# Rotate an 8192 by 8192 fp32 matrix by 90 degrees

A Trainium2 kernel in Tile, and a series of changes to it. Each change is traced through the code, then its result is given.

The matrix is handled as 16 macro blocks of 1024 rows by 4096 columns, each loaded as 8 row tiles and stored as 8 outputs, one per 512-column group. VectorE writes the loaded tiles column-reversed, all into `ring` except one corner chunk that goes back into its landing buffer in every macro but the last, either plainly or with 32 by 32 quadrant transposes. Plain columns are transposed by TensorE into `ps` and evicted by ScalarE, while quadrant columns are placed by copies shared among VectorE, GpSimd and ScalarE; for the middle macros output 0 uses both ways. Loads go out on the ScalarE and Sync queues, stores on Sync, and the output buffers rotate by `out_buf`. Explicit semaphores order everything, and most macros are played from recorded operations in loops whose wait values must advance by constant steps.

## The reference

~~~python
import numpy as np
def setup_inputs():
    return {
        "x": np.random.randn(8192, 8192).astype(np.float32),
        "k": 1,
    }
def reference(x: np.ndarray, k: int) -> np.ndarray:
    return np.rot90(x, k)
import numpy as _np_drawn
_drawn = setup_inputs
def setup_inputs():
    _np_drawn.random.seed(146725708)
    return _drawn()
~~~

## The kernel

This version passes the check below.

~~~python
import copy
import concourse.bass as bass
import concourse.tile as tile
from concourse import mybir
P = 128
R = 1024
T = R // P
W = 4096
G = 4
J = W // (G * P)
CH = G * P
F = G * R
SLOTS = T * J - 1
Q = 32
BY_DVE = 3
BY_POOL = 7
LAST_DVE = 6
LAST_POOL = 6
LAST_PE = [0, 1, 3, 5, 7]
BY_PE = [0, 4]
EARLY = range(T + 2)
BOTH = EARLY[-4:]
END = T
H = 2
LAND = 2
OUTS = 3
LINE = 1024
START = [1, 0, 2, 1, 0, 2, 1, 0]
TURN = [[1, 2, 0, 1, 0, 2, 1, 0], [2, 1, 0, 2, 0, 1, 2, 0]]
TIGHT = 4
HEAD = 224
def whole_reads(nc):
    for fn in nc.m.functions:
        for block in fn.blocks:
            for n, ins in enumerate(block.instructions):
                if not isinstance(ins, mybir.InstDMACopy):
                    continue
                src = ins.ins[0]
                ap = [list(d) for d in src.ap]
                if len(ap) == 3 and ap[2][0] == 1 and ap[1][0] == ap[2][1]:
                    ap = [ap[0], [1, 1], [1, ap[1][1] * ap[2][1]]]
                    block.instructions[n] = copy.replace(
                        ins,
                        ins=[copy.replace(src, ap=ap)],
                        ant_dge_precooked=False,
                    )
class Rows:
    def __init__(self, x, top, few, cols):
        self.x, self.top, self.few, self.cols = x, top, few, cols
    def at(self, shift):
        if isinstance(shift, int):
            return self.x[self.top + shift : self.top + shift + P, self.cols][self.few, :]
        return self.x[bass.ds(self.top + shift, P), self.cols]
    def key(self):
        return (str(self.few), str(self.cols))
def key_of(v):
    if isinstance(v, bass.AP):
        return (v.tensor.name, v.offset, str(list(v.ap)))
    if isinstance(v, Rows):
        return v.key()
    return str(v)
class Op:
    def __init__(self, name, args, kwargs):
        self.name, self.args, self.kwargs, self.inc = name, args, kwargs, None
    def then_inc(self, sem, n=1):
        assert self.inc is None
        self.inc = (sem, n)
    def key(self):
        if self.name == "wait_ge":
            return (self.name, str(self.args[0]))
        named = sorted((k, key_of(v)) for k, v in self.kwargs.items())
        return (self.name, [key_of(v) for v in self.args], named, str(self.inc))
    def run(self, e, shift=0, value=None):
        if self.name == "wait_ge":
            e.wait_ge(self.args[0], self.args[1] if value is None else value)
            return
        kwargs = {k: v.at(shift) if isinstance(v, Rows) else v for k, v in self.kwargs.items()}
        i = getattr(e, self.name)(*self.args, **kwargs)
        if self.inc:
            i.then_inc(*self.inc)
class Program:
    def __init__(self):
        self.parts, self.now = {}, None
    def part(self, kk):
        self.now = self.parts.setdefault(kk, [])
    def __getattr__(self, name):
        def record(*args, **kwargs):
            op = Op(name, args, kwargs)
            self.now.append(op)
            return op
        return record
    def play(self, nc, e, first=None, times=0):
        span = range(first, first + 2 * times) if times else range(0)
        for kk, ops in self.parts.items():
            if kk not in span:
                for op in ops:
                    op.run(e)
            elif kk == first:
                self.loop(nc, e, first, times)
    def loop(self, nc, e, first, times):
        turns = [
            [op for kk in (first + 2 * i, first + 2 * i + 1) for op in self.parts[kk]]
            for i in range(times)
        ]
        for i, ops in enumerate(turns):
            assert len(ops) == len(turns[0]), (str(e.engine), i, len(ops), len(turns[0]))
            for a, b in zip(ops, turns[0]):
                assert a.key() == b.key(), (str(e.engine), i, a.key(), b.key())
        with nc.Fori(1, times + 1, engines=[e.engine]) as i:
            passed = nc.alloc_semaphore("passed") if e is nc.gpsimd else None
            waited = False
            for ops in zip(*turns):
                op = ops[0]
                if waited and op.name != "wait_ge" and passed is not None:
                    e.sem_inc(passed, 1)
                waited = op.name == "wait_ge"
                if op.name == "wait_ge":
                    n = [o.args[1] for o in ops]
                    step = n[1] - n[0]
                    assert n == [n[0] + k * step for k in range(times)]
                    assert n[0] > 0 and step >= 0
                    op.run(e, value=i * step + (n[0] - step) if step else n[0])
                    continue
                left = [v.top for o in ops for v in o.kwargs.values() if isinstance(v, Rows)]
                if left:
                    step = left[1] - left[0]
                    assert left == [left[0] + k * step for k in range(times)]
                    op.run(e, shift=i * step - step)
                else:
                    op.run(e)
def slot(kk, t, j):
    return t * J + j if kk % 2 == 0 else j * J + t
def kernel_body(tc: tile.TileContext, x: bass.AP, k: bass.AP, out: bass.AP):
    nc = tc.nc
    assert k == 1, f"only k=1 supported, got {k}"
    nc.at_finalize(whole_reads)
    N, M = x.shape
    dt = x.dtype
    macros = [(r0, c0) for r0 in range(0, N, R) for c0 in range(0, M, W)]
    KK = len(macros)
    n_out = KK * J
    n_load = KK * T
    assert T == J
    outs = [(kk, range(T), [j]) for kk in range(KK - 1) for j in range(J)]
    wide = T // END
    for t in range(0, T, END):
        outs.append((KK - 1, range(t, t + END), range(wide)))
    outs += [(KK - 1, range(T), [j]) for j in range(wide, J)]
    assert len(outs) == n_out
    outs = [(*o, [(j, g * P) for j in reversed(o[2]) for g in range(G)]) for o in outs]
    def by_pe(kk):
        if kk == 0:
            return list(range(J))
        if kk == KK - 1:
            return LAST_PE
        return BY_PE if kk < KK - 2 else [*range(0, J, 2), J - 1]
    def mixed(kk, j):
        return j == 0 and 0 < kk < KK - 1
    def whole(kk, t):
        return [j for j in by_pe(kk) if t == T - 1 or not mixed(kk, j)]
    def in_quadrants(kk, t, j):
        return j not in whole(kk, t)
    both = [mixed(kk, js[0]) for kk, _, js, _ in outs]
    moved = [in_quadrants(kk, 0, js[0]) for kk, _, js, _ in outs]
    FIRST = [n_out - J, n_out - J + 1]
    parts, evicted, seen = {}, {}, 0
    for n, (kk, ts, js, blocks) in enumerate(outs):
        if moved[n] and not both[n]:
            continue
        rows = len(ts) * P
        end = len(blocks) * rows
        ends = [F // H, F - CH, F] if kk < KK - 1 else [F // H, end]
        if kk < KK - 1 and js[0] == J - 1:
            ends = [F // H, F // H + rows, F]
        spans = [range(lo, hi, P) for lo, hi in zip([0, *ends], ends)]
        halves = [(i + (kk == KK - 1)) % H for i in range(len(spans))]
        order = [seen + i for i in range(len(spans))]
        if n in FIRST:
            tiles = [range(T // 2), range(T // 2, T)]
            if n == FIRST[0]:
                tiles = [range(T // 2), range(T // 2, T - 1), [T - 1]]
            spans = [[g * rows + t * P for g in range(G) for t in few] for few in tiles]
            halves = [1, 0, 0][: len(spans)]
            order = [seen, seen + 1, seen + 3] if n == FIRST[0] else [seen - 1, seen + 1]
        elif both[n]:
            spans = [[g * rows + (T - 1) * P for g in range(G)]]
        elif kk < KK - 1 and js[0] == 0:
            tiles = [range(T // 2), range(T // 2, T - 1), [T - 1]]
            spans = [[g * rows + t * P for g in range(G) for t in few] for few in tiles]
        parts[n] = []
        for span, h, k in zip(spans, halves, order):
            cols = [
                f
                for f in span
                if kk == KK - 1 or js[0] < J - 1 or ts[f % rows // P] < T - 1
            ]
            parts[n].append((k, h, tuple(cols)))
            evicted[k] = seen
            seen += 1
    def moved_until(n):
        return sum(moved[: n + 1])
    def turned_until(n):
        return sum(len(parts[i]) for i in range(n + 1) if i in parts)
    head = nc.alloc_sbuf_tensor("head", [P, HEAD], dt)
    ident, scratch = head[:, :P], head[:, P : P + 1]
    bufs = [nc.alloc_sbuf_tensor(f"buf{i}", [P, F], dt) for i in range(LAND + OUTS)]
    ring = nc.alloc_sbuf_tensor("ring", [P, SLOTS * CH], dt)
    for b in bufs:
        assert nc.lookup_mloc(b).addr % LINE == 0
    ps = [
        nc.alloc_psum_tensor(f"ps{h}", [P, F // H], mybir.dt.float32)
        for h in range(H)
    ]
    corner = ps[1][:, F // H - CH :]
    s_id = nc.alloc_semaphore("s_id")
    s_land = [nc.alloc_semaphore(f"s_land{i}") for i in range(LAND + OUTS)]
    s_store = [nc.alloc_semaphore(f"s_store{i}") for i in range(LAND + OUTS)]
    s_rev = nc.alloc_semaphore("s_rev")
    s_half = nc.alloc_semaphore("s_half")
    s_ev = nc.alloc_semaphore("s_ev")
    s_corner = nc.alloc_semaphore("s_corner")
    s_freed = nc.alloc_semaphore("s_freed")
    s_act = nc.alloc_semaphore("s_act")
    s_dve = nc.alloc_semaphore("s_dve")
    s_pool = nc.alloc_semaphore("s_pool")
    def load_buf(m):
        if m < T:
            return m % (LAND + OUTS)
        return LAND + 2 if m == T else (m - T - 1) % LAND
    def out_buf(n):
        e = n - (KK * J - J)
        if e < 0:
            return LAND + (START if n < J else TURN[n // J % 2])[n % J]
        ends = [load_buf(n_load - 2)]
        ends += [LAND + OUTS - 1, load_buf(n_load - 1)]
        ends += [LAND + i for i in reversed(range(OUTS - 1))]
        return ends[e % len(ends)]
    def once(e):
        seen = {}
        def wait(sem, n):
            if seen.get(sem, 0) < n:
                seen[sem] = n
                e.wait_ge(sem, n)
        return wait
    def room_for(wait, n):
        b = out_buf(n)
        stores = [i for i in range(n) if out_buf(i) == b]
        loads = [i for i in range(n_load) if load_buf(i) == b]
        if stores:
            wait(s_store[b], 16 * len(stores))
        elif loads:
            taken(wait, loads[-1])
    def tight(n):
        return J <= n < n_out - J and n % J == TIGHT
    def taken(wait, m):
        kk, t = divmod(m, T)
        wait(s_rev, max(rev[m, j] for j in range(J)))
        if t == T - 1 and kk < KK - 1:
            wait(s_corner, kk + 1)
    def strides(js, unit):
        for n in range(len(js), 0, -1):
            if len(js) % n:
                continue
            step = js[1] - js[0] if n > 1 else 1
            jump = js[n] - js[0] if n < len(js) else 0
            if js == [js[0] + i * jump + k * step for i in range(len(js) // n) for k in range(n)]:
                return [[jump * unit, len(js) // n]] * (n < len(js)) + [[step * unit, n]]
    def split(js):
        while js:
            n = max(n for n in range(1, len(js) + 1) if strides(js[:n], 1))
            yield js[:n]
            js = js[n:]
    pieces, rev = {}, {}
    done = 0
    for m in range(n_load):
        kk, t = divmod(m, T)
        here = whole(kk, t)
        rest = [j for j in range(J) if j not in here]
        if kk == KK - 1:
            got = [here, rest] if t < T - 1 else [here[:1], here[1:-1], rest, here[-1:]]
        elif t < T - 1:
            got = [here, rest]
        else:
            inner = [j for j in here if 0 < j < J - 1]
            got = [here[:1], [j for j in rest if j < J - 1], [J - 1], inner]
        got = [part for js in got for part in split(js)]
        pieces[m] = got
        for js in got:
            done += 1
            for j in js:
                rev[m, j] = done
    def at(v, first, dims):
        return bass.AP(
            tensor=v.tensor, offset=v[:, first : first + 1].offset, ap=[v.ap[0], *dims]
        )
    def landed(b, js):
        return at(bufs[b][:], (js[0] + 1) * CH - 1, [*strides(js, CH), [-1, CH]])
    def chunk(kk, t, js):
        if (kk, t, js[0]) == (KK - 1, T - 1, J - 1):
            return at(ring[:], 0, [[CH, 1], [1, CH]])
        places = [slot(kk, t, j) for j in js]
        assert max(places) < SLOTS
        return at(ring[:], places[0] * CH, [*strides(places, CH), [1, CH]])
    def moves(n, share):
        kk, ts, (j,), _ = outs[n]
        rows = len(ts) * P
        ends = (0, J - 1) if both[n] else (J - 1,)
        places = [slot(kk, t, j) for t in ts if t < T - 1 or j not in ends]
        ((step, tiles),) = strides(places, CH)
        for a, q in share:
            yield (
                at(
                    bufs[out_buf(n)][q * Q : q * Q + Q, :],
                    a * Q,
                    [[rows, G], [P, tiles], [1, Q]],
                ),
                at(
                    ring[a * Q : a * Q + Q, :],
                    places[0] * CH + q * Q,
                    [[P, G], [step, tiles], [1, Q]],
                ),
            )
    pairs = [(a, q) for a in range(P // Q) for q in range(P // Q)]
    def shares(n):
        d, g = (BY_DVE, BY_POOL) if n < n_out - J else (LAST_DVE, LAST_POOL)
        return pairs[:d], pairs[d : d + g], pairs[d + g :]
    def load(e, m, queue):
        r0, c0 = macros[m // T]
        b = load_buf(m)
        rows = slice(0, P)
        if m in BOTH:
            rows = slice(0 if queue is nc.scalar else 1, P, 2)
        r = r0 + m % T * P
        e.dma_start(
            out=bufs[b][rows, :], in_=Rows(x, r, rows, slice(c0, c0 + W))
        ).then_inc(s_land[b], 16)
    def queues(m):
        if m in BOTH:
            return [nc.scalar, nc.sync]
        return [nc.sync if m in EARLY and m % 2 else nc.scalar]
    def load_in_turn(e, m, queue):
        if queue not in queues(m):
            return
        last = [i for i in range(m) if load_buf(i) == load_buf(m)]
        taken(e.wait_ge, last[-1])
        load(e, m, queue)
    def landings(m):
        return 16 * sum(1 + (i in BOTH) for i in range(m + 1) if load_buf(i) == load_buf(m))
    def turned_in(n):
        kk, _, (j,), _ = outs[n]
        return rev[kk * T + T - 1 - (j == J - 1 or both[n]), j]
    with tc.tile_critical():
        for m in range(LAND + OUTS):
            for e in queues(m):
                program = Program()
                program.part(-1)
                load(program, m, e)
                program.play(nc, e)
    tc.close()
    tc.compile()
    def by_gpsimd(e):
        e.part(-1)
        e.memset(ident, 0.0).then_inc(s_id, 1)
        e.wait_ge(s_id, 1)
        e.affine_select(
            out=ident,
            in_=ident,
            compare_op=mybir.AluOpType.not_equal,
            fill=1.0,
            base=0,
            pattern=[[-1, P]],
            channel_multiplier=1,
        ).then_inc(s_id, 1)
        wait = once(e)
        for n, (kk, _, js, _) in enumerate(outs):
            e.part(kk)
            if moved[n]:
                room_for(wait, n)
                wait(s_rev, turned_in(n))
                share = shares(n)[1]
                for c, (to, of) in enumerate(moves(n, share)):
                    if c == len(share) - 1:
                        wait(s_act, moved_until(n))
                        wait(s_dve, moved_until(n))
                    i = e.tensor_copy(out=to, in_=of)
                i.then_inc(s_pool, 1)
    def by_sync(e):
        e.part(-1)
        wait = once(e)
        for m in EARLY[LAND + OUTS :]:
            load_in_turn(e, m, nc.sync)
        for n, (kk, ts, js, blocks) in enumerate(outs):
            r0, c0 = macros[kk]
            rows = len(ts) * P
            b = out_buf(n)
            if moved[n]:
                wait(s_pool, moved_until(n))
            if n in parts:
                wait(s_ev, turned_until(n))
            groups = len(blocks)
            top = M - c0 - js[0] * CH - groups * P
            left = r0 + ts[0] * P
            e.dma_start(
                out=out[top : top + groups * P, left : left + rows].rearrange(
                    "(g m) f -> m g f", m=P
                ),
                in_=bufs[b][:, : groups * rows].rearrange("m (g f) -> m g f", f=rows),
            ).then_inc(s_store[b], 16)
    def by_vector(e):
        wait = once(e)
        for m in range(n_load):
            kk, t = divmod(m, T)
            e.part(kk)
            b = load_buf(m)
            n = m - T
            if n >= 0 and moved[n]:
                room_for(wait, n)
                wait(s_rev, turned_in(n))
                for to, of in moves(n, shares(n)[0]):
                    i = e.tensor_copy(out=to, in_=of)
                i.then_inc(s_dve, 1)
            e.wait_ge(s_land[b], landings(m))
            if n >= 0:
                if moved[n]:
                    e.wait_ge(s_pool, moved_until(n))
                if n in parts:
                    e.wait_ge(s_half, turned_until(n))
            for js in pieces[m]:
                if (m, js[0]) == (n_load - 1, J - 1):
                    e.wait_ge(s_half, turned_until(KK * J - J))
                if kk < KK - 1 and (t, js[0]) == (T - 1, J - 1):
                    wait(s_rev, rev[m, 0])
                    e.tensor_copy(
                        out=at(bufs[b][:], 0, [[CH, 1], [1, CH]]), in_=landed(b, js)
                    ).then_inc(s_rev, 1)
                    continue
                turn = e.transpose if in_quadrants(kk, t, js[0]) else e.tensor_copy
                turn(out=chunk(kk, t, js), in_=landed(b, js)).then_inc(s_rev, 1)
        for n in range(n_out - J, n_out):
            if moved[n]:
                room_for(wait, n)
                wait(s_rev, turned_in(n))
                for to, of in moves(n, shares(n)[0]):
                    i = e.tensor_copy(out=to, in_=of)
                i.then_inc(s_dve, 1)
    def in_turn():
        for n in parts:
            if n == FIRST[0]:
                early, late = parts[n], parts[FIRST[1]]
                yield n, early[:2]
                yield FIRST[1], late[:1]
                yield n, early[2:]
                yield FIRST[1], late[1:]
            elif n != FIRST[1]:
                yield n, parts[n]
    def by_tensor(e):
        e.part(-1)
        wait = once(e)
        e.wait_ge(s_id, 2)
        used = {}
        for n, some in in_turn():
            kk, ts, js, blocks = outs[n]
            e.part(kk)
            rows = len(ts) * P
            order = [(part, f) for part in some for f in part[2]]
            if js[0] == 0 and kk < KK - 1:
                late = parts[n][-1]
                order.sort(key=lambda o: (o[0] == late, o[1] % rows, o[1]))
            last = dict(order)
            for part, f in order:
                _, h, cols = part
                j, off = blocks[f // rows]
                t = ts[f % rows // P]
                if kk < KK - 1 and js[0] == 0 and f == parts[n][-1][2][0]:
                    m = kk * T + T - 1
                    wait(s_rev, rev[m, J - 1])
                    wait(s_freed, kk)
                    for g in range(G):
                        i = e.transpose(
                            corner[:, g * P : g * P + P],
                            bufs[load_buf(m)][:, g * P : g * P + P],
                            ident,
                        )
                    i.then_inc(s_corner, 1)
                if n == KK * J - J and h:
                    wait(s_freed, KK - 1)
                if used.get(h, part) != part:
                    wait(s_ev, evicted[used[h][0]] + 1)
                wait(s_rev, rev[kk * T + t, j])
                if part == parts[n][0] and f == last[part] and n != FIRST[1] and not tight(n) and not both[n]:
                    room_for(wait, n)
                to = cols.index(f) * P
                i = e.transpose(
                    ps[h][:, to : to + P],
                    chunk(kk, t, [j])[:, 0, off : off + P],
                    ident,
                )
                if f == last[part]:
                    i.then_inc(s_half, 1)
                    used[h] = part
    def load_behind(n):
        kk, _, js, _ = outs[n]
        if both[n]:
            return len(shares(n)[2])
        if not moved[n]:
            return len(parts[n]) - 1 if js[0] == 0 and kk else 0
        return 3 if js[0] > 1 and n - 1 in parts else None
    def by_scalar(e):
        e.part(-1)
        wait = once(e)
        e.wait_ge(s_id, 2)
        e.copy(scratch, ident[:, :1])
        for m in EARLY[LAND + OUTS :]:
            load_in_turn(e, m, nc.scalar)
        for n, (kk, ts, js, blocks) in enumerate(outs):
            e.part(kk)
            rows = len(ts) * P
            b = out_buf(n)
            copies = list(moves(n, shares(n)[2])) if moved[n] else []
            steps = copies + parts.get(n, [])
            due = load_behind(n)
            due = len(steps) if due is None else due
            for i, step in enumerate(steps):
                if i == due:
                    load_behind_output(e, n)
                if i == 0:
                    if moved[n] or tight(n) or n == FIRST[1] or (kk < KK - 1 and js[0] == J - 1):
                        room_for(wait, n)
                if kk < KK - 1 and js[0] == J - 1 and i == (1 if copies else 0):
                    e.wait_ge(s_corner, kk + 1)
                    e.copy(
                        at(bufs[b][:], rows - P, [[rows, G], [1, P]]),
                        at(corner, 0, [[P, G], [1, P]]),
                    ).then_inc(s_freed, 1)
                if i < len(copies):
                    to, of = step
                    op = e.copy(to, of)
                    if i == len(copies) - 1:
                        op.then_inc(s_act, 1)
                    continue
                k, h, cols = step
                e.wait_ge(s_half, k + 1)
                run, deep = len(cols) * P, 1
                if cols[-1] - cols[0] >= run:
                    run = P * sum(f // rows == cols[0] // rows for f in cols)
                    deep = len(cols) * P // run
                e.copy(
                    at(bufs[b][:], cols[0], [[rows, deep], [1, run]]),
                    at(ps[h][:], 0, [[run, deep], [1, run]]),
                ).then_inc(s_ev, 1)
            if due == len(steps):
                load_behind_output(e, n)
    def load_behind_output(e, n):
        m = n + T + 1
        if m not in EARLY and m < n_load:
            load_in_turn(e, m, nc.scalar)
    for e, by, first, times in (
        (nc.sync, by_sync, None, 0),
        (nc.gpsimd, by_gpsimd, 1, 6),
        (nc.vector, by_vector, 2, 6),
        (nc.tensor, by_tensor, 2, 6),
        (nc.scalar, by_scalar, 1, 6),
    ):
        program = Program()
        by(program)
        program.play(nc, e, first, times)
    last = {out_buf(n): n for n in range(n_out)}
    for b in sorted(last, key=last.get):
        nc.sync.wait_ge(s_store[b], 16 * sum(out_buf(n) == b for n in range(n_out)))
_INS = ['x', 'k']
_OUTS = [((8192, 8192), 'float32')]
_NUMBERS = {'k': 1}
def kernel(**inputs):
    import numpy as _np
    import concourse.bacc as _bacc
    import concourse.tile as _tile
    from concourse import mybir as _mybir
    from concourse.bass_utils import run_bass_kernel_spmd as _run
    nc = _bacc.Bacc("TRN2", target_bir_lowering=False, num_devices=1)
    arrays, args = {}, []
    for name in _INS:
        if name in _NUMBERS:
            args.append(_NUMBERS[name])
            continue
        a = _np.ascontiguousarray(inputs[name])
        if a.dtype.kind in "iu":
            a = a.astype(_np.int64)
        arrays[f"in_{name}_dram"] = a
        args.append(nc.dram_tensor(f"in_{name}_dram", a.shape, _mybir.dt.from_np(a.dtype), kind="ExternalInput").ap())
    for i, (shape, dtype) in enumerate(_OUTS):
        dt = _mybir.dt.from_np(_np.dtype(dtype))
        args.append(nc.dram_tensor(f"out_{i}_dram", shape, dt, kind="ExternalOutput").ap())
    with _tile.TileContext(nc) as tc:
        kernel_body(tc, *args)
    r = _run(nc, [arrays], core_ids=[0])
    got = tuple(r.results[0][f"out_{i}_dram"] for i in range(len(_OUTS)))
    return got[0]
~~~

## The check

Each version is built for the chip and then run in the instruction-level simulator with its race detector on. The run must end, and the outputs must be finite and agree with the reference within bounds. A version can fail by a data race (a PSUM bank conflict among them), a semaphore race, a deadlock, NaN or inf, wrong values, a read of memory that it has not written, or a refusal by the build. The simulator fills memory that was never written with NaN and refuses most reads of bytes that still belong to an earlier tile. Tile gives a tile its slot at its first write; tiles of one tag take their slots in the order in which the code first writes them, while other ready work may be reordered; a deadlock over slots is found when the kernel is built.

## Change 1, to the kernel above

~~~diff
--- before.py
+++ after.py
@@ -28,6 +28,7 @@
 START = [1, 0, 2, 1, 0, 2, 1, 0]
 TURN = [[1, 2, 0, 1, 0, 2, 1, 0], [2, 1, 0, 2, 0, 1, 2, 0]]
 TIGHT = 4
+FILLS = 3
 HEAD = 224
 def whole_reads(nc):
     for fn in nc.m.functions:
@@ -156,12 +157,19 @@
         return BY_PE if kk < KK - 2 else [*range(0, J, 2), J - 1]
     def mixed(kk, j):
         return j == 0 and 0 < kk < KK - 1
+    def staged(kk, j):
+        return j == TIGHT and 0 < kk < KK - 2
     def whole(kk, t):
-        return [j for j in by_pe(kk) if t == T - 1 or not mixed(kk, j)]
+        return [
+            j for j in by_pe(kk) if t == T - 1 or not (mixed(kk, j) or staged(kk, j))
+        ]
     def in_quadrants(kk, t, j):
         return j not in whole(kk, t)
     both = [mixed(kk, js[0]) for kk, _, js, _ in outs]
-    moved = [in_quadrants(kk, 0, js[0]) for kk, _, js, _ in outs]
+    stage = [staged(kk, js[0]) for kk, _, js, _ in outs]
+    moved = [
+        in_quadrants(kk, 0, js[0]) and not staged(kk, js[0]) for kk, _, js, _ in outs
+    ]
     FIRST = [n_out - J, n_out - J + 1]
     parts, evicted, seen = {}, {}, 0
     for n, (kk, ts, js, blocks) in enumerate(outs):
@@ -182,7 +190,7 @@
             spans = [[g * rows + t * P for g in range(G) for t in few] for few in tiles]
             halves = [1, 0, 0][: len(spans)]
             order = [seen, seen + 1, seen + 3] if n == FIRST[0] else [seen - 1, seen + 1]
-        elif both[n]:
+        elif both[n] or stage[n]:
             spans = [[g * rows + (T - 1) * P for g in range(G)]]
         elif kk < KK - 1 and js[0] == 0:
             tiles = [range(T // 2), range(T // 2, T - 1), [T - 1]]
@@ -207,10 +215,8 @@
     ring = nc.alloc_sbuf_tensor("ring", [P, SLOTS * CH], dt)
     for b in bufs:
         assert nc.lookup_mloc(b).addr % LINE == 0
-    ps = [
-        nc.alloc_psum_tensor(f"ps{h}", [P, F // H], mybir.dt.float32)
-        for h in range(H)
-    ]
+    psum = nc.alloc_psum_tensor("psum", [P, F], mybir.dt.float32)
+    ps = [psum[:, h * F // H : (h + 1) * F // H] for h in range(H)]
     corner = ps[1][:, F // H - CH :]
     s_id = nc.alloc_semaphore("s_id")
     s_land = [nc.alloc_semaphore(f"s_land{i}") for i in range(LAND + OUTS)]
@@ -218,6 +224,8 @@
     s_rev = nc.alloc_semaphore("s_rev")
     s_half = nc.alloc_semaphore("s_half")
     s_ev = nc.alloc_semaphore("s_ev")
+    s_fill = nc.alloc_semaphore("s_fill")
+    s_stage = nc.alloc_semaphore("s_stage")
     s_corner = nc.alloc_semaphore("s_corner")
     s_freed = nc.alloc_semaphore("s_freed")
     s_act = nc.alloc_semaphore("s_act")
@@ -314,6 +322,22 @@
                     a * Q,
                     [[rows, G], [P, tiles], [1, Q]],
                 ),
+                at(
+                    ring[a * Q : a * Q + Q, :],
+                    places[0] * CH + q * Q,
+                    [[P, G], [step, tiles], [1, Q]],
+                ),
+            )
+    UP = (T - 1) * P
+    def staged_until(n):
+        return sum(stage[: n + 1])
+    def fills(n):
+        kk, _, (j,), _ = outs[n]
+        places = [slot(kk, t, j) for t in range(T - 1)]
+        ((step, tiles),) = strides(places, CH)
+        for a, q in pairs:
+            yield (
+                at(psum[q * Q : q * Q + Q, :], a * Q, [[UP, G], [P, tiles], [1, Q]]),
                 at(
                     ring[a * Q : a * Q + Q, :],
                     places[0] * CH + q * Q,
@@ -423,6 +447,8 @@
             if n >= 0:
                 if moved[n]:
                     e.wait_ge(s_pool, moved_until(n))
+                if stage[n]:
+                    e.wait_ge(s_fill, staged_until(n))
                 if n in parts:
                     e.wait_ge(s_half, turned_until(n))
             for js in pieces[m]:
@@ -484,7 +510,9 @@
                     i.then_inc(s_corner, 1)
                 if n == KK * J - J and h:
                     wait(s_freed, KK - 1)
-                if used.get(h, part) != part:
+                if stage[n]:
+                    wait(s_stage, staged_until(n))
+                elif used.get(h, part) != part:
                     wait(s_ev, evicted[used[h][0]] + 1)
                 wait(s_rev, rev[kk * T + t, j])
                 if part == parts[n][0] and f == last[part] and n != FIRST[1] and not tight(n) and not both[n]:
@@ -498,6 +526,8 @@
                 if f == last[part]:
                     i.then_inc(s_half, 1)
                     used[h] = part
+                    if stage[n]:
+                        used[1] = part
     def load_behind(n):
         kk, _, js, _ = outs[n]
         if both[n]:
@@ -520,12 +550,16 @@
             steps = copies + parts.get(n, [])
             due = load_behind(n)
             due = len(steps) if due is None else due
+            if stage[n]:
+                fill(e, wait, n, range(3 * FILLS, len(pairs)))
             for i, step in enumerate(steps):
                 if i == due:
                     load_behind_output(e, n)
                 if i == 0:
                     if moved[n] or tight(n) or n == FIRST[1] or (kk < KK - 1 and js[0] == J - 1):
                         room_for(wait, n)
+                    if stage[n]:
+                        evict_stage(e, b, rows)
                 if kk < KK - 1 and js[0] == J - 1 and i == (1 if copies else 0):
                     e.wait_ge(s_corner, kk + 1)
                     e.copy(
@@ -546,10 +580,28 @@
                     deep = len(cols) * P // run
                 e.copy(
                     at(bufs[b][:], cols[0], [[rows, deep], [1, run]]),
-                    at(ps[h][:], 0, [[run, deep], [1, run]]),
+                    at(ps[h], 0, [[run, deep], [1, run]]),
                 ).then_inc(s_ev, 1)
             if due == len(steps):
                 load_behind_output(e, n)
+            for i in range(1, 4):
+                if n + i < n_out and stage[n + i]:
+                    fill(e, wait, n + i, range((3 - i) * FILLS, (4 - i) * FILLS))
+    def fill(e, wait, n, some):
+        wait(s_rev, rev[outs[n][0] * T + T - 2, TIGHT])
+        every = list(fills(n))
+        for i in some:
+            op = e.copy(*every[i])
+            if i == len(every) - 1:
+                op.then_inc(s_fill, 1)
+    def evict_stage(e, b, rows):
+        for g in range(0, G, 2):
+            op = e.copy(
+                at(bufs[b][:], g * rows, [[rows, 2], [1, UP]]),
+                at(psum[:], g * UP, [[UP, 2], [1, UP]]),
+            )
+            if g == 0:
+                op.then_inc(s_stage, 1)
     def load_behind_output(e, n):
         m = n + T + 1
         if m not in EARLY and m < n_load:
~~~

This change has ScalarE gather the first seven tiles of the `TIGHT` column of middle macros into `psum` with `fill`, and copy them out with `evict_stage`, instead of transposing them on TensorE. Two things are to be checked: whether each `fill` write to `psum` is ordered after the earlier reads of those columns, and whether `evict_stage` reads `psum` only once the `fill` writes it needs have completed.

At output 8 (macro 1, `j` = 0) ScalarE makes six quadrant copies, the sixth incrementing `s_act`, issues load 17, then evicts `ps[0]` columns 0 to 511, raising `s_ev` to 25. After output 9 it calls `fill` for output 12, entries 0 to 2, which write across `psum` columns 0 to 3583. `fill` waits only on `s_rev`. The furthest count ScalarE holds comes from load 18, whose `taken` names load 16. There `by_vector` waited for `s_pool` 1, which carries the sixth copy, and `s_half` 25, which only lets the eviction begin. Nothing ScalarE waits for carries `s_ev` 25, so the write is unordered with that read. Output 9's six copies stand between them on ScalarE's queue, but queue order is not a wait, and the race detector asks for one.

At output 12 `evict_stage` follows entries 9 to 15. Entry 15 increments `s_fill`, for which `by_vector` alone waits. ScalarE reads its own writes with no wait for them, a second fault, met later because entries 0 to 2 are issued three outputs earlier.

Verdict: it fails with a data race.

Result: the version failed with a data race.

~~~text
RaceCondition: Single-core race (core 0)
WRITE(psum) without proper synchronization with prior op READ(psum) which is Activation instruction #48, but this WRITE is only synchronized with Activation instructions through #46.
Prior Instruction I-2017 : ACT TensorCopy wait:S[s_half]>=R[Activation_tmp_2014] out=[dt.float32@buf4_set+896:[[4096, 128], [1024, 4], [1, 128]]] in=[dt.float32@psum_set:[[4096, 128], [1, 512]]]  update:S[s_ev]++1
Current Instruction I-2040 : ACT TensorCopy wait:S[s_rev]>=R[Activation_tmp_2037] out=[dt.float32@psum_set:[[4096, 32], [128, 28], [1, 32]]] in=[dt.float32@ring_set+16384:[[32256, 32], [128, 4], [512, 7], [1, 32]]] 
~~~

## Change 2, to the kernel above

~~~diff
--- before.py
+++ after.py
@@ -395,7 +395,7 @@
             b = out_buf(n)
             if moved[n]:
                 wait(s_pool, moved_until(n))
-            if n in parts:
+            else:
                 wait(s_ev, turned_until(n))
             groups = len(blocks)
             top = M - c0 - js[0] * CH - groups * P
@@ -423,7 +423,7 @@
             if n >= 0:
                 if moved[n]:
                     e.wait_ge(s_pool, moved_until(n))
-                if n in parts:
+                else:
                     e.wait_ge(s_half, turned_until(n))
             for js in pieces[m]:
                 if (m, js[0]) == (n_load - 1, J - 1):
~~~

This change makes the waits on `s_ev` in `by_sync` and on `s_half` in `by_vector` apply only to outputs that are not `moved`. Two things are to be checked: whether the store of an output in `both` starts only after ScalarE has evicted its last tile into the buffer, and whether `by_vector` overwrites that output's `ring` chunks only after TensorE has read them.

Outputs in `both` (`j` = 0 of macros 1 to 14) are `moved` and also in `parts`, so an `else` after `if moved[n]` skips them. For output 8, `by_sync` is left with `wait(s_pool, moved_until(n))`, count 1. GpSimd gives that count after `s_act` 1 and `s_dve` 1. ScalarE's `steps` are `copies + parts.get(n, [])`: the sixth copy increments `s_act`, and the eviction of the last tile comes after it, writing columns 896 to 1023 of each 1024 in `buf4` and raising `s_ev` to 25. The store reads all 4096 columns of `buf4` having waited for `s_ev` 24 only, at output 7. No line orders that read after the eviction's write.

In `by_vector`, load 16 now waits for `s_pool` 1 but not for `s_half` 25. TensorE reads `slot(1, 7, 0)` = 7 for output 8, and load 16 writes `slot(2, 0, 7)` = 7. That is a second race. It comes later: the store is Sync's next instruction once `s_pool` reaches 1, while VectorE first writes pieces [4] and [0, 1, 2, 3] before [5, 6, 7].

Verdict: it fails with a data race.

Result: the version failed with a data race.

~~~text
RaceCondition: Single-core race (core 0)
READ(buf4) without proper synchronization with prior op WRITE(buf4) which is Activation instruction #48, but this READ is only synchronized with Activation instructions through #46. The current op is SDMA packets on HWDGE queue of SP (qSPDynamicHW) engines 0,1,2,3,4,5,6,7,8,9,10,11,12,13,14,15 (#15 on engine 0).
Prior Instruction I-2125 : ACT TensorCopy wait:S[s_half]>=R[Activation_tmp_2122] out=[dt.float32@buf4_set+896:[[4096, 128], [1024, 4], [1, 128]]] in=[dt.float32@ps0_set:[[2048, 128], [1, 512]]]  update:S[s_ev]++1
[cut]
~~~

## Change 3, to the kernel above

~~~diff
--- before.py
+++ after.py
@@ -274,7 +274,7 @@
     done = 0
     for m in range(n_load):
         kk, t = divmod(m, T)
-        here = whole(kk, t)
+        here = by_pe(kk)
         rest = [j for j in range(J) if j not in here]
         if kk == KK - 1:
             got = [here, rest] if t < T - 1 else [here[:1], here[1:-1], rest, here[-1:]]
@@ -304,8 +304,7 @@
     def moves(n, share):
         kk, ts, (j,), _ = outs[n]
         rows = len(ts) * P
-        ends = (0, J - 1) if both[n] else (J - 1,)
-        places = [slot(kk, t, j) for t in ts if t < T - 1 or j not in ends]
+        places = [slot(kk, t, j) for t in ts if (t, j) != (T - 1, J - 1)]
         ((step, tiles),) = strides(places, CH)
         for a, q in share:
             yield (
~~~

This change groups `pieces` by `by_pe(kk)` instead of `whole(kk, t)`, and lets `moves` include the last tile of outputs in `both`. Two things are to be checked: whether every column of a piece needs the operation that `in_quadrants` picks from `js[0]`, and whether every `ring` chunk that `moves` reads has been written by the count `turned_in` returns.

For macros 1 to 13 `by_pe(kk)` is [0, 4], and `split` makes it one piece. At `t` < 7, `in_quadrants(kk, t, 0)` is true, since `whole` drops the mixed column 0, so `e.transpose` handles the whole piece. Column 4 is in `whole`, and TensorE transposes it fully again, so its values are wrong. That shows only when the finished output is compared.

`moves` for output 8 now spans eight tiles, `slot(1, t, 0)` = 0 to 7. GpSimd and VectorE wait for `turned_in(8)`, which still subtracts one for `both[n]` and returns `rev[14, 0]`. Macro 0 gives 10 increments of `s_rev` and loads 8 to 14 give two each, so that count is 23. Slot 7 is written by the first piece of load 15, increment 25. GpSimd can therefore read slot 7 while it still holds macro 0's chunk. In front of its write VectorE waits only for load 15 to land and for TensorE's `s_half`, because output 7 is not `moved`. GpSimd's read and VectorE's write of slot 7 in `ring` have no order, and this is met during the run.

Verdict: it fails with a data race.

Result: the version failed with a data race.

~~~text
RaceCondition: Single-core race (core 0)
WRITE(ring) without proper synchronization with prior op READ(ring) which is Pool instruction #8, but this WRITE is only synchronized with Pool instructions through #7.
Prior Instruction I-406 :  PL TensorCopy out=[dt.float32@buf4_set+393216:[[4096, 32], [128, 32], [1, 32]]] in=[dt.float32@ring_set+96:[[32256, 32], [128, 4], [512, 8], [1, 32]]] 
Current Instruction I-824 : DVE TensorCopy wait:S[s_half]>=24 out=[dt.float32@ring_set+3584:[[32256, 128], [1, 512]]] in=[dt.float32@buf0_set+511:[[4096, 128], [-1, 512]]]  update:S[s_rev]++1
~~~

## Change 4, to the kernel above

~~~diff
--- before.py
+++ after.py
@@ -28,6 +28,7 @@
 START = [1, 0, 2, 1, 0, 2, 1, 0]
 TURN = [[1, 2, 0, 1, 0, 2, 1, 0], [2, 1, 0, 2, 0, 1, 2, 0]]
 TIGHT = 4
+FILLS = 3
 HEAD = 224
 def whole_reads(nc):
     for fn in nc.m.functions:
@@ -156,12 +157,19 @@
         return BY_PE if kk < KK - 2 else [*range(0, J, 2), J - 1]
     def mixed(kk, j):
         return j == 0 and 0 < kk < KK - 1
+    def staged(kk, j):
+        return j == TIGHT and 0 < kk < KK - 2
     def whole(kk, t):
-        return [j for j in by_pe(kk) if t == T - 1 or not mixed(kk, j)]
+        return [
+            j for j in by_pe(kk) if t == T - 1 or not (mixed(kk, j) or staged(kk, j))
+        ]
     def in_quadrants(kk, t, j):
         return j not in whole(kk, t)
     both = [mixed(kk, js[0]) for kk, _, js, _ in outs]
-    moved = [in_quadrants(kk, 0, js[0]) for kk, _, js, _ in outs]
+    stage = [staged(kk, js[0]) for kk, _, js, _ in outs]
+    moved = [
+        in_quadrants(kk, 0, js[0]) and not staged(kk, js[0]) for kk, _, js, _ in outs
+    ]
     FIRST = [n_out - J, n_out - J + 1]
     parts, evicted, seen = {}, {}, 0
     for n, (kk, ts, js, blocks) in enumerate(outs):
@@ -182,7 +190,7 @@
             spans = [[g * rows + t * P for g in range(G) for t in few] for few in tiles]
             halves = [1, 0, 0][: len(spans)]
             order = [seen, seen + 1, seen + 3] if n == FIRST[0] else [seen - 1, seen + 1]
-        elif both[n]:
+        elif both[n] or stage[n]:
             spans = [[g * rows + (T - 1) * P for g in range(G)]]
         elif kk < KK - 1 and js[0] == 0:
             tiles = [range(T // 2), range(T // 2, T - 1), [T - 1]]
@@ -207,10 +215,8 @@
     ring = nc.alloc_sbuf_tensor("ring", [P, SLOTS * CH], dt)
     for b in bufs:
         assert nc.lookup_mloc(b).addr % LINE == 0
-    ps = [
-        nc.alloc_psum_tensor(f"ps{h}", [P, F // H], mybir.dt.float32)
-        for h in range(H)
-    ]
+    psum = nc.alloc_psum_tensor("psum", [P, F], mybir.dt.float32)
+    ps = [psum[:, h * F // H : (h + 1) * F // H] for h in range(H)]
     corner = ps[1][:, F // H - CH :]
     s_id = nc.alloc_semaphore("s_id")
     s_land = [nc.alloc_semaphore(f"s_land{i}") for i in range(LAND + OUTS)]
@@ -218,6 +224,8 @@
     s_rev = nc.alloc_semaphore("s_rev")
     s_half = nc.alloc_semaphore("s_half")
     s_ev = nc.alloc_semaphore("s_ev")
+    s_fill = nc.alloc_semaphore("s_fill")
+    s_stage = nc.alloc_semaphore("s_stage")
     s_corner = nc.alloc_semaphore("s_corner")
     s_freed = nc.alloc_semaphore("s_freed")
     s_act = nc.alloc_semaphore("s_act")
@@ -314,6 +322,22 @@
                     a * Q,
                     [[rows, G], [P, tiles], [1, Q]],
                 ),
+                at(
+                    ring[a * Q : a * Q + Q, :],
+                    places[0] * CH + q * Q,
+                    [[P, G], [step, tiles], [1, Q]],
+                ),
+            )
+    UP = (T - 1) * P
+    def staged_until(n):
+        return sum(stage[: n + 1])
+    def fills(n):
+        kk, _, (j,), _ = outs[n]
+        places = [slot(kk, t, j) for t in range(T - 1)]
+        ((step, tiles),) = strides(places, CH)
+        for a, q in pairs:
+            yield (
+                at(psum[q * Q : q * Q + Q, :], a * Q, [[UP, G], [P, tiles], [1, Q]]),
                 at(
                     ring[a * Q : a * Q + Q, :],
                     places[0] * CH + q * Q,
@@ -423,6 +447,8 @@
             if n >= 0:
                 if moved[n]:
                     e.wait_ge(s_pool, moved_until(n))
+                if stage[n]:
+                    e.wait_ge(s_fill, staged_until(n))
                 if n in parts:
                     e.wait_ge(s_half, turned_until(n))
             for js in pieces[m]:
@@ -484,7 +510,9 @@
                     i.then_inc(s_corner, 1)
                 if n == KK * J - J and h:
                     wait(s_freed, KK - 1)
-                if used.get(h, part) != part:
+                if stage[n]:
+                    wait(s_stage, staged_until(n))
+                elif used.get(h, part) != part:
                     wait(s_ev, evicted[used[h][0]] + 1)
                 wait(s_rev, rev[kk * T + t, j])
                 if part == parts[n][0] and f == last[part] and n != FIRST[1] and not tight(n) and not both[n]:
@@ -498,6 +526,8 @@
                 if f == last[part]:
                     i.then_inc(s_half, 1)
                     used[h] = part
+                    if stage[n]:
+                        used[1] = part
     def load_behind(n):
         kk, _, js, _ = outs[n]
         if both[n]:
@@ -520,12 +550,16 @@
             steps = copies + parts.get(n, [])
             due = load_behind(n)
             due = len(steps) if due is None else due
+            if stage[n]:
+                fill(e, wait, n, range(3 * FILLS, len(pairs)))
             for i, step in enumerate(steps):
                 if i == due:
                     load_behind_output(e, n)
                 if i == 0:
                     if moved[n] or tight(n) or n == FIRST[1] or (kk < KK - 1 and js[0] == J - 1):
                         room_for(wait, n)
+                    if stage[n]:
+                        evict_stage(e, b, rows)
                 if kk < KK - 1 and js[0] == J - 1 and i == (1 if copies else 0):
                     e.wait_ge(s_corner, kk + 1)
                     e.copy(
@@ -546,10 +580,29 @@
                     deep = len(cols) * P // run
                 e.copy(
                     at(bufs[b][:], cols[0], [[rows, deep], [1, run]]),
-                    at(ps[h][:], 0, [[run, deep], [1, run]]),
+                    at(ps[h], 0, [[run, deep], [1, run]]),
                 ).then_inc(s_ev, 1)
             if due == len(steps):
                 load_behind_output(e, n)
+            for i in range(1, 4):
+                if n + i < n_out and stage[n + i]:
+                    fill(e, wait, n + i, range((3 - i) * FILLS, (4 - i) * FILLS))
+    def fill(e, wait, n, some):
+        wait(s_rev, rev[outs[n][0] * T + T - 2, TIGHT])
+        wait(s_ev, turned_until(n - 1))
+        every = list(fills(n))
+        for i in some:
+            op = e.copy(*every[i])
+            if i == len(every) - 1:
+                op.then_inc(s_fill, 1)
+    def evict_stage(e, b, rows):
+        for g in range(0, G, 2):
+            op = e.copy(
+                at(bufs[b][:], g * rows, [[rows, 2], [1, UP]]),
+                at(psum[:], g * UP, [[UP, 2], [1, UP]]),
+            )
+            if g == 0:
+                op.then_inc(s_stage, 1)
     def load_behind_output(e, n):
         m = n + T + 1
         if m not in EARLY and m < n_load:
~~~

This change stages the `TIGHT` column of middle macros through `psum` with ScalarE's `fill` and `evict_stage`, with `fill` waiting on `s_rev` and `s_ev`. Two things are to be checked: whether the `s_ev` count covers every earlier eviction from the columns `fill` overwrites, and whether TensorE's last-tile transposes and `evict_stage` touch `psum` only after the accesses they depend on.

For output 12, `fill` waits for `turned_until(11)`: 24 evictions of macro 0 and one of output 8, so `s_ev` 25. Between outputs 8 and 12 nothing else is evicted from columns 0 to 3583, and the corner copy reads columns 3584 upward. The first place holds.

TensorE waits for `s_stage` 1, which the first `evict_stage` copy gives after reading columns 0 to 1791; the last-tile transposes write columns 0 to 511, so they are ordered. `evict_stage` itself reads what ScalarE's 16 entries wrote: 0 to 5 before output 11's copies, 6 to 8 after them, 9 to 15 at output 12. Ahead of it stand load 21, whose `taken` names load 19, and `room_for(12)`. At load 19 `by_vector` waited for `s_pool` 4, which carries output 11's `s_act` and no later entry. `room_for` carries the store of output 10. `s_fill` is waited for only in `by_vector`, at load 20. The Trainium skill's VectorE page says that AWS's compiler treats a same-engine read after a write as needing a semaphore. Entries 6 to 15 have none, so the read of `psum` races.

Verdict: it fails with a data race.

Result: the version failed with a data race.

~~~text
RaceCondition: Single-core race (core 0)
READ(psum) without proper synchronization with prior op WRITE(psum) which is Activation instruction #76, but this READ is only synchronized with Activation instructions through #74.
Prior Instruction I-2083 : ACT TensorCopy out=[dt.float32@psum_set+262176:[[4096, 32], [128, 28], [1, 32]]] in=[dt.float32@ring_set+1048640:[[32256, 32], [128, 4], [512, 7], [1, 32]]] 
Current Instruction I-2106 : ACT TensorCopy wait:S[s_store2]>=R[Activation_tmp_2103] out=[dt.float32@buf2_set:[[4096, 128], [1024, 2], [1, 896]]] in=[dt.float32@psum_set:[[4096, 128], [1, 1792]]]  update:S[s_stage]++1
~~~

## Change 5, to the kernel above

~~~diff
--- before.py
+++ after.py
@@ -149,23 +149,16 @@
     assert len(outs) == n_out
     outs = [(*o, [(j, g * P) for j in reversed(o[2]) for g in range(G)]) for o in outs]
     def by_pe(kk):
-        if kk == 0:
-            return list(range(J))
         if kk == KK - 1:
             return LAST_PE
-        return BY_PE if kk < KK - 2 else [*range(0, J, 2), J - 1]
-    def mixed(kk, j):
-        return j == 0 and 0 < kk < KK - 1
-    def whole(kk, t):
-        return [j for j in by_pe(kk) if t == T - 1 or not mixed(kk, j)]
-    def in_quadrants(kk, t, j):
-        return j not in whole(kk, t)
-    both = [mixed(kk, js[0]) for kk, _, js, _ in outs]
-    moved = [in_quadrants(kk, 0, js[0]) for kk, _, js, _ in outs]
+        return BY_PE if kk < KK - 2 else [*BY_PE, J - 2, J - 1]
+    def in_quadrants(kk, j):
+        return j not in by_pe(kk)
+    moved = [in_quadrants(kk, js[0]) for kk, _, js, _ in outs]
     FIRST = [n_out - J, n_out - J + 1]
     parts, evicted, seen = {}, {}, 0
     for n, (kk, ts, js, blocks) in enumerate(outs):
-        if moved[n] and not both[n]:
+        if moved[n]:
             continue
         rows = len(ts) * P
         end = len(blocks) * rows
@@ -182,8 +175,6 @@
             spans = [[g * rows + t * P for g in range(G) for t in few] for few in tiles]
             halves = [1, 0, 0][: len(spans)]
             order = [seen, seen + 1, seen + 3] if n == FIRST[0] else [seen - 1, seen + 1]
-        elif both[n]:
-            spans = [[g * rows + (T - 1) * P for g in range(G)]]
         elif kk < KK - 1 and js[0] == 0:
             tiles = [range(T // 2), range(T // 2, T - 1), [T - 1]]
             spans = [[g * rows + t * P for g in range(G) for t in few] for few in tiles]
@@ -274,7 +265,7 @@
     done = 0
     for m in range(n_load):
         kk, t = divmod(m, T)
-        here = whole(kk, t)
+        here = by_pe(kk)
         rest = [j for j in range(J) if j not in here]
         if kk == KK - 1:
             got = [here, rest] if t < T - 1 else [here[:1], here[1:-1], rest, here[-1:]]
@@ -304,8 +295,7 @@
     def moves(n, share):
         kk, ts, (j,), _ = outs[n]
         rows = len(ts) * P
-        ends = (0, J - 1) if both[n] else (J - 1,)
-        places = [slot(kk, t, j) for t in ts if t < T - 1 or j not in ends]
+        places = [slot(kk, t, j) for t in ts if (t, j) != (T - 1, J - 1)]
         ((step, tiles),) = strides(places, CH)
         for a, q in share:
             yield (
@@ -348,7 +338,7 @@
         return 16 * sum(1 + (i in BOTH) for i in range(m + 1) if load_buf(i) == load_buf(m))
     def turned_in(n):
         kk, _, (j,), _ = outs[n]
-        return rev[kk * T + T - 1 - (j == J - 1 or both[n]), j]
+        return rev[kk * T + T - 1 - (j == J - 1), j]
     with tc.tile_critical():
         for m in range(LAND + OUTS):
             for e in queues(m):
@@ -395,7 +385,7 @@
             b = out_buf(n)
             if moved[n]:
                 wait(s_pool, moved_until(n))
-            if n in parts:
+            else:
                 wait(s_ev, turned_until(n))
             groups = len(blocks)
             top = M - c0 - js[0] * CH - groups * P
@@ -423,7 +413,7 @@
             if n >= 0:
                 if moved[n]:
                     e.wait_ge(s_pool, moved_until(n))
-                if n in parts:
+                else:
                     e.wait_ge(s_half, turned_until(n))
             for js in pieces[m]:
                 if (m, js[0]) == (n_load - 1, J - 1):
@@ -434,7 +424,7 @@
                         out=at(bufs[b][:], 0, [[CH, 1], [1, CH]]), in_=landed(b, js)
                     ).then_inc(s_rev, 1)
                     continue
-                turn = e.transpose if in_quadrants(kk, t, js[0]) else e.tensor_copy
+                turn = e.transpose if in_quadrants(kk, js[0]) else e.tensor_copy
                 turn(out=chunk(kk, t, js), in_=landed(b, js)).then_inc(s_rev, 1)
         for n in range(n_out - J, n_out):
             if moved[n]:
@@ -487,7 +477,7 @@
                 if used.get(h, part) != part:
                     wait(s_ev, evicted[used[h][0]] + 1)
                 wait(s_rev, rev[kk * T + t, j])
-                if part == parts[n][0] and f == last[part] and n != FIRST[1] and not tight(n) and not both[n]:
+                if part == parts[n][0] and f == last[part] and n != FIRST[1] and not tight(n):
                     room_for(wait, n)
                 to = cols.index(f) * P
                 i = e.transpose(
@@ -500,11 +490,9 @@
                     used[h] = part
     def load_behind(n):
         kk, _, js, _ = outs[n]
-        if both[n]:
-            return len(shares(n)[2])
         if not moved[n]:
             return len(parts[n]) - 1 if js[0] == 0 and kk else 0
-        return 3 if js[0] > 1 and n - 1 in parts else None
+        return 3 if js[0] > 1 and not moved[n - 1] else None
     def by_scalar(e):
         e.part(-1)
         wait = once(e)
@@ -532,10 +520,10 @@
                         at(bufs[b][:], rows - P, [[rows, G], [1, P]]),
                         at(corner, 0, [[P, G], [1, P]]),
                     ).then_inc(s_freed, 1)
-                if i < len(copies):
+                if moved[n]:
                     to, of = step
                     op = e.copy(to, of)
-                    if i == len(copies) - 1:
+                    if i == len(steps) - 1:
                         op.then_inc(s_act, 1)
                     continue
                 k, h, cols = step
@@ -558,7 +546,7 @@
         (nc.sync, by_sync, None, 0),
         (nc.gpsimd, by_gpsimd, 1, 6),
         (nc.vector, by_vector, 2, 6),
-        (nc.tensor, by_tensor, 2, 6),
+        (nc.tensor, by_tensor, 1, 6),
         (nc.scalar, by_scalar, 1, 6),
     ):
         program = Program()
~~~

This change drops the mixed outputs, so each column goes wholly through TensorE or quadrant moves (the corner tile of a moved column 7 excepted), shortens `by_pe` for the first and next-to-last macros, and starts TensorE's loop at macro 1. Two things are to be checked: whether TensorE's recorded operations and waits repeat with constant steps from macro 1, and whether macro 0's moved outputs write their buffers only after `room_for` covers the loads there.

In macros 0 to 13 `by_pe` gives [0, 4], so each macro has six parts and 19 increments of `s_rev`: two for each of seven loads, five for the last. In macro 1 TensorE's surviving `s_ev` waits are 6, 7, 9 and 10, and in macro 3 they are 18, 19, 21 and 22, a step of 12. `s_rev` steps by 38 and `s_freed` by 2, from 1. `room_for(8)` asks 32 of `s_store[4]` and `room_for(24)` asks 112; every later turn adds 80. What differs in macro 0, such as the dropped `s_freed` 0, `load_buf(7)` and the untight output 4, stays outside the loop.

Macro 0 now moves outputs 1, 2, 3, 5, 6 and 7. Output 1 uses `buf2`, which has no earlier store, so `room_for` takes load 7: `s_rev` 19 and `s_corner` 1, which also puts ScalarE's copies after macro 0's last write to `ring`. Output 2 uses `buf4` and takes load 8, `s_rev` 21. VectorE finishes load 8 before it moves output 2 at load 10. Outputs 3, 5, 6 and 7 wait for earlier stores in their buffers. All three movers call `room_for`, so no landed tile is overwritten.

Verdict: it passes the check.

Result: the version passed the check.

## Change 6, on top of change 5

~~~diff
--- before.py
+++ after.py
@@ -211,8 +211,8 @@
     s_ev = nc.alloc_semaphore("s_ev")
     s_corner = nc.alloc_semaphore("s_corner")
     s_freed = nc.alloc_semaphore("s_freed")
+    s_dve = nc.alloc_semaphore("s_dve")
     s_act = nc.alloc_semaphore("s_act")
-    s_dve = nc.alloc_semaphore("s_dve")
     s_pool = nc.alloc_semaphore("s_pool")
     def load_buf(m):
         if m < T:
@@ -221,10 +221,10 @@
     def out_buf(n):
         e = n - (KK * J - J)
         if e < 0:
-            return LAND + (START if n < J else TURN[n // J % 2])[n % J]
+            return LAND + TURN[n // J % 2][n % J]
         ends = [load_buf(n_load - 2)]
-        ends += [LAND + OUTS - 1, load_buf(n_load - 1)]
-        ends += [LAND + i for i in reversed(range(OUTS - 1))]
+        ends += [LAND + i for i in reversed(range(OUTS))]
+        ends += [load_buf(n_load - 1)]
         return ends[e % len(ends)]
     def once(e):
         seen = {}
@@ -504,8 +504,7 @@
             e.part(kk)
             rows = len(ts) * P
             b = out_buf(n)
-            copies = list(moves(n, shares(n)[2])) if moved[n] else []
-            steps = copies + parts.get(n, [])
+            steps = list(moves(n, shares(n)[2])) if moved[n] else parts[n]
             due = load_behind(n)
             due = len(steps) if due is None else due
             for i, step in enumerate(steps):
@@ -514,7 +513,7 @@
                 if i == 0:
                     if moved[n] or tight(n) or n == FIRST[1] or (kk < KK - 1 and js[0] == J - 1):
                         room_for(wait, n)
-                if kk < KK - 1 and js[0] == J - 1 and i == (1 if copies else 0):
+                if kk < KK - 1 and js[0] == J - 1 and i == (1 if moved[n] else 0):
                     e.wait_ge(s_corner, kk + 1)
                     e.copy(
                         at(bufs[b][:], rows - P, [[rows, G], [1, P]]),
~~~

This change takes the first macro's output buffers from `TURN` instead of `START`, reorders the last macro's buffers in `out_buf`, and simplifies `by_scalar`'s steps. Two things are to be checked: whether the `room_for` wait for output 1, now in the buffer of load `T`, can be met on every engine, and whether each last-macro output writes its buffer only after earlier loads and stores there finish.

Output 1 now goes to `buf4`, whose last load is 8, so `room_for` asks `s_rev` 21. VectorE writes load 8 before it moves output 1 at load 9, and load 8, once landed, needs only `s_half` 3 from output 0. Every engine can pass.

The last macro's buffers become 1, 4, 3, 2, 0, 1, 4, 3. Output 120 takes load 126, output 124 takes load 127, and the others wait for earlier stores, so no buffer is written early.

What decides is the read of `ring`. GpSimd and VectorE call `wait(s_rev, turned_in(n))`; ScalarE's copies have `room_for` and no such wait. In the version it starts from, output 122 used `buf0`, where `room_for` took load 127. Now it uses `buf3`, with 38 earlier stores, and waits for the store of output 118. ScalarE's last load, 127, waited for load 125. Output 121's `s_half` carries increment 322, piece [1, 3, 5] of load 127. Column 2's last tile is in piece [2, 4, 6], increment 323. ScalarE reads that chunk with nothing ordering it after VectorE's transpose.

Verdict: it fails with a data race.

Result: the version failed with a data race.

~~~text
RaceCondition: Single-core race (core 0)
READ(ring) without proper synchronization with prior op WRITE(ring) which is DVE instruction #587, but this READ is only synchronized with DVE instructions through #586.
Prior Instruction I-1201 : DVE StreamTranspose out=[dt.float32@ring_set+11776:[[32256, 128], [8192, 3], [1, 512]]] in=[dt.float32@buf0_set+1535:[[4096, 128], [1024, 3], [-1, 512]]]  update:S[s_rev]++1
Current Instruction I-2515 : ACT TensorCopy wait:S[s_store3]>=608 out=[dt.float32@buf3_set+96:[[4096, 32], [128, 32], [1, 32]]] in=[dt.float32@ring_set+3104768:[[32256, 32], [128, 4], [512, 8], [1, 32]]] 
~~~
